# A change to a kernel

A Trainium2 kernel in raw Bass. Each change is traced through the code before it is run; then its result is given, and at the end why.

## The inputs

From the reference program:

~~~python
D_MODEL = 1024
BATCH = 1
SEQ = 512
DEPTH = 2
CHUNK = 64
N_A = DEPTH // 2
N_B = DEPTH - N_A
N_MEM = 256
MEM_HEADS = 4
MEM_HEAD_DIM = D_MODEL // 16
MEM_W = MEM_HEADS * MEM_HEAD_DIM
GM_W = D_MODEL - MEM_W
GM_GROUPS = 6
GM_GC = GM_W // GM_GROUPS
GM_CHUNK = 128
SB_W = D_MODEL - MEM_W
SB_HEAD_DIM = 64
SB_HEADS = SB_W // SB_HEAD_DIM
SB_BLOCK = 128
D_FF = 2816
EPS = 1e-6
kernel_name = "yoco_gmlp_stickbreaking_macaron_memory"
_drawn_inputs = setup_inputs
def setup_inputs(seed: int = 0) -> dict:
    key = jax.random.key(seed)
    ks = iter(jax.random.split(key, 32))
    f32 = jnp.float32
    def w(shape, fan_in):
        return jax.random.normal(next(ks), shape, f32) * (fan_in ** -0.5)
    def gain(shape):
        return 1.0 + 0.02 * jax.random.normal(next(ks), shape, f32)
    return {
        "x": jax.random.normal(next(ks), (BATCH, SEQ, D_MODEL), f32),
        "mem": jax.random.normal(next(ks), (BATCH, N_MEM, D_MODEL), f32),
        "ffn1_norm": gain((DEPTH, D_MODEL)),
        "ffn1_w_gate": w((DEPTH, D_MODEL, D_FF), D_MODEL),
        "ffn1_w_up": w((DEPTH, D_MODEL, D_FF), D_MODEL),
        "ffn1_w_down": w((DEPTH, D_FF, D_MODEL), D_FF),
        "mix_norm": gain((DEPTH, D_MODEL)),
        "ffn2_norm": gain((DEPTH, D_MODEL)),
        "ffn2_w_gate": w((DEPTH, D_MODEL, D_FF), D_MODEL),
        "ffn2_w_up": w((DEPTH, D_MODEL, D_FF), D_MODEL),
        "ffn2_w_down": w((DEPTH, D_FF, D_MODEL), D_FF),
        "mem_norm": gain((D_MODEL,)),
        "w_mem_kv": w((DEPTH, D_MODEL, 2 * MEM_W), D_MODEL),
        "a_w_in": w((N_A, D_MODEL, 2 * GM_W + MEM_W), D_MODEL),
        "a_v_norm": gain((N_A, GM_W)),
        "a_w_spatial": w((N_A, GM_GROUPS, GM_CHUNK, GM_CHUNK), GM_CHUNK),
        "a_b_spatial": gain((N_A, GM_GROUPS, GM_CHUNK)),
        "a_w_out": w((N_A, GM_W + MEM_W, D_MODEL), GM_W + MEM_W),
        "kv_norm": gain((D_MODEL,)),
        "w_kv": w((D_MODEL, 2 * SB_W), D_MODEL),
        "b_w_in": w((N_B, D_MODEL, SB_W + MEM_W), D_MODEL),
        "b_w_out": w((N_B, SB_W + MEM_W, D_MODEL), SB_W + MEM_W),
        "final_norm": gain((D_MODEL,)),
    }
def setup_inputs(seed=0):
    import zlib
    import numpy as np
    out = dict(_drawn_inputs(seed))
    spreads = {}
    factors = {'ffn1_norm': 4.786,
     'mix_norm': 3.402,
     'ffn2_norm': 6.236,
     'mem_norm': 8.0,
     'a_v_norm': 6.907,
     'a_b_spatial': 6.236,
     'kv_norm': 31.04,
     'final_norm': 7.94}
    for name, (base, spread) in spreads.items():
        noise = np.random.default_rng([zlib.crc32(name.encode()), seed]).standard_normal(out[name].shape)
        drawn = base * np.exp(spread * noise) if base else spread * noise
        out[name] = __import__('jax').numpy.asarray(drawn.astype(out[name].dtype))
    for name, factor in factors.items():
        out[name] = (out[name] * factor).astype(out[name].dtype)
    return out
~~~

## The kernel

This version passes the check below. Parts that the changes do not touch are left out, as marked.

~~~python
from contextlib import ExitStack
import concourse.bass as bass
from concourse import mybir
F32 = mybir.dt.float32
F32R = mybir.dt.float32r
I32 = mybir.dt.int32
ACT = mybir.ActivationFunctionType
ALU = mybir.AluOpType
AXX = mybir.AxisListType.X
P = 128
D = 1024
T = 512
NM = 256
FF = 2816
DK = D // P
TT = T // P
MT = NM // P
MW = 256
MH, HD = 4, 64
GW = D - MW
GK = GW // P
SH = GW // HD
# ... lines 23 to 25 left out
UC = 256
UNIT = DK * UC
PARTS = (12, 10)
assert sum(PARTS) * P == FF
class Plan:
    def __init__(self):
# ... lines 32 to 36 left out
        def ffn():
            parts = []
            for f in PARTS:
                gu = take(f)
# ... lines 41 to 43 left out
        self.mem = take(4)
        self.a_in = take(7)
        self.a_out = take(4)
        self.ffn[0].append(ffn())
        self.kv = take(6)
        self.ffn[1].append(ffn())
        self.b_in = take(4)
        self.b_out = take(4)
# ... lines 52 to 61 stand in the diff
A_AT = {0: 0, 1: 512, 2: 896, 3: 1152}
def trunk_program(nc, a, out):
    ctx = ExitStack()
    with ctx:
        at = [16512]
# ... lines 67 to 71 left out
        def place(name, shape, offset, dt=F32):
            return nc.alloc_sbuf_tensor_at(name, shape, dt, offset=offset)
        def sem(name):
            return ctx.enter_context(nc.semaphore(name))
# ... lines 76 to 81 left out
        xT = place("xT", [P, DK, T], r_x)
        u_hi = place("u_hi", [P, DK, T], r_u, F32R)
        u_lo = place("u_lo", [P, DK, T], r_u + 16384, F32R)
        mid_hi = place("mid_hi", [P, PARTS[0], T], r_mid_hi, F32R)
        mid_lo = place("mid_lo", [P, PARTS[0], T], r_mid_lo, F32R)
        raw = place("raw", [P, 2, UNIT], r_raw)
        w_hi = place("w_hi", [P, 2, UNIT], r_whi, F32R)
        w_lo = place("w_lo", [P, 2, UNIT], r_wlo, F32R)
# ... lines 90 to 94 left out
        x_in = place("x_in", [P, TT, D], r_mid_hi)
        gains_in = place("gains_in", [GAINS, P], r_mid_lo)
        m_hi = place("m_hi", [P, DK, NM], r_tok_a, F32R)
        m_lo = place("m_lo", [P, DK, NM], r_tok_a + 8192, F32R)
        mem_in = place("mem_in", [P, MT, D], r_tok_a + 16384)
# ... lines 100 to 116 left out
        l_sb = place("l_sb", [P, 2, ZW], r_u + 15360)
# ... lines 118 to 120 left out
        ident = place("ident", [P, P], region(0.5))
        ones = place("ones", [P, P], region(0.5))
        gains = place("gains", [P, GAINS], region(0.5))
        mask = place("mask", [P, ZW], region(5))
        rinv = place("rinv", [P, T], region(2))
        ssq = place("ssq", [P, T], region(2))
        r_rms = region(6)
        rms = place("rms", [P, T], r_rms)
        sq = place("sq", [P, 2, T], r_rms + 2048)
# ... lines 130 to 135 left out
        rms_col = place("rms_col", [P, TT], small + 64)
        st_v = place("st_v", [P, 2, TT], small + 96)
        r_v = place("r_v", [P, TT], small + 160)
        top = place("top", [P, 2, TT], small + 192)
        tot = place("tot", [P, 2, TT], small + 256)
# ... lines 141 to 147 stand in the diff
        s_msq, s_mrms, s_mrinv = sem("s_msq"), sem("s_mrms"), sem("s_mrinv")
        s_mnorm, s_mT = sem("s_mnorm"), sem("s_mT")
        s_m_hi, s_m_lo = sem("s_m_hi"), sem("s_m_lo")
        s_xT, s_x0 = sem("s_xT"), sem("s_x0")
        s_raw = [sem("s_raw0"), sem("s_raw1")]
        s_whi, s_wlo = sem("s_whi"), sem("s_wlo")
        s_unit, s_evac = sem("s_unit"), sem("s_evac")
        s_uhi, s_ulo = sem("s_uhi"), sem("s_ulo")
        s_sq, s_acc = sem("s_sq"), sem("s_acc")
        s_ss, s_rms, s_rinv = sem("s_ss"), sem("s_rms"), sem("s_rinv")
        s_ssc, s_rmsc, s_rcol = sem("s_ssc"), sem("s_rmsc"), sem("s_rcol")
        s_silu, s_prod, s_mhi, s_mlo = sem("s_silu"), sem("s_prod"), sem("s_mhi"), sem("s_mlo")
        s_in_ws, s_wsp, s_wsT = sem("s_in_ws"), sem("s_wsp"), sem("s_wsT")
        s_gelu, s_vsq, s_vrms, s_rv, s_vn = sem("s_gelu"), sem("s_vsq"), sem("s_vrms"), sem("s_rv"), sem("s_vn")
        s_mix, s_mixed, s_yg = sem("s_mix"), sem("s_mixed"), sem("s_yg")
        s_gyhi, s_gylo = sem("s_gyhi"), sem("s_gylo")
        s_sc, s_max, s_top, s_exp, s_tot, s_pm = (sem("s_sc"), sem("s_max"), sem("s_top"), sem("s_exp"),
                                                  sem("s_tot"), sem("s_pm"))
        s_pt, s_pmT, s_pv, s_pyhi, s_pylo = sem("s_pt"), sem("s_pmT"), sem("s_pv"), sem("s_pyhi"), sem("s_pylo")
        s_z, s_zs, s_abs, s_relu, s_em, s_ln = sem("s_z"), sem("s_zs"), sem("s_abs"), sem("s_relu"), sem("s_em"), sem("s_ln")
        s_scan, s_w, s_a, s_at, s_aT = sem("s_scan"), sem("s_w"), sem("s_a"), sem("s_at"), sem("s_aT")
        s_bv, s_byhi, s_bylo = sem("s_bv"), sem("s_byhi"), sem("s_bylo")
        s_xg, s_ft, s_out_d, s_out_a, s_out = sem("s_xg"), sem("s_ft"), sem("s_out_d"), sem("s_out_a"), sem("s_out")
        U_FFN = ((0, 2), (4, 6))
        U_MIX, U_KV = (1, 5), 3
        N_FFN = ((0, 2), (3, 5))
        N_MIX, N_FINAL = (1, 4), 6
        N_KV = 3
# ... lines 176 to 181 left out
        def rows(w):
            return w.rearrange("(k p) n -> p k n", p=P)
        def raw_v(n, k):
            return raw[:, n % 2, 0:PLAN.size[n]].rearrange("p (k n) -> p k n", k=k)
        def whi_v(n, k):
            return w_hi[:, n % 2, 0:PLAN.size[n]].rearrange("p (k n) -> p k n", k=k)
        def wlo_v(n, k):
            return w_lo[:, n % 2, 0:PLAN.size[n]].rearrange("p (k n) -> p k n", k=k)
        block = ctx.enter_context(nc.Block())
        @block.sync
# ... lines 192 to 198 stand in the diff
                    load(n + j, 0, rows(w)[:, :, j * UC:(j + 1) * UC], DK)
            def load_ffn(l, name, parts, peel=0):
                gate, up = rows(a[f"{name}_w_gate"][l]), rows(a[f"{name}_w_up"][l])
# ... lines 202 to 210 stand in the diff
                        load(gu + peel + 1, i, up[:, :, bass.ds(i * P + (f0 + peel) * P, UC)], DK)
                    peel = 0
                    with sp.Fori(0, DK // 2) as j:
                        i = j * 2
# ... lines 215 to 227 stand in the diff
            load_columns(PLAN.a_in, a_v[:, 0:2 * UC])
            sp.wait_ge(s_unit, PLAN.a_in)
            sp.dma_start(ws_in[:], a["a_w_spatial"][0].rearrange("g t s -> t g s")).then_inc(s_in_ws, 16)
            sp.dma_start(bs[:], a["a_b_spatial"][0].partition_broadcast(P)).then_inc(s_in_ws, 16)
            load_columns(PLAN.a_in + 2, a_v[:, 2 * UC:])
# ... lines 233 to 242 left out
            for t in range(TT):
                sp.wait_ge(s_out_d, t + 1)
                sp.wait_ge(s_out_a, t + 1)
                sp.dma_start(out[0, t * P:(t + 1) * P, :], y_out[:, t, :]).then_inc(s_out, 16)
            sp.wait_ge(s_out, 16 * TT)
        @block.gpsimd
        def _(pool):
            nc.gpsimd.memset(ident[:], 0.0).then_inc(s_clear, 1)
# ... lines 251 to 254 left out
            nc.gpsimd.affine_select(out=ident[:], in_=ident[:], compare_op=ALU.not_equal, fill=1.0,
                                    base=0, pattern=[[-1, P]], channel_multiplier=1).then_inc(s_const, 1)
            for i in range(TT):
                diag = mask[:, Z_AT[i] + i * P:Z_AT[i] + (i + 1) * P]
                nc.gpsimd.affine_select(out=diag, in_=diag, compare_op=ALU.is_gt, fill=-1e30,
# ... lines 260 to 268 stand in the diff
                    while n + k < end and PLAN.size[n + k] == PLAN.size[n]:
                        k += 1
                    if k > 1:
                        with pool.Fori(0, k // 2) as j:
                            i = j * 2
# ... lines 274 to 279 left out
            for h in range(SH):
                pool.wait_ge(s_scan, h + 1)
                nc.gpsimd.tensor_tensor(z_sb[:, h % 3, :], z_sb[:, h % 3, :], s_sb[h % 2][:],
                                        ALU.subtract).then_inc(s_w, 1)
            lo_until(PLAN.b_out + 2, PLAN.total)
# ... lines 285 to 293 stand in the diff
                return nc.tensor.matmul(dst, s_lo, m_hi_, start=False, stop=last)
# ... lines 295 to 309 stand in the diff
            def unit_N(n, o_hi, o_lo, tiles=TT, ready=None, middle=None):
                weights(n, 0)
                wh, wl = whi_v(n, DK), wlo_v(n, DK)
# ... lines 313 to 318 stand in the diff
                        last = three(ps[:, bank, col:col + UC], o_hi[:, k, toks], o_lo[:, k, toks],
                                     wh[:, k, :], wl[:, k, :], k == 0, k == DK - 1)
                    if t == 1 and middle:
                        middle()
                last.then_inc(s_unit, 1)
            def u_ready(event):
                def ready(k):
                    pe.wait_ge(s_ulo, DK * event + k + 1)
# ... lines 327 to 333 stand in the diff
                    for t in range(TT):
                        last = nc.tensor.matmul(ps[:, 6, t:t + 1], ssq[:, t * P:(t + 1) * P], ones[:, 0:1],
                                                start=True, stop=True)
                    last.then_inc(s_ssc, 1)
            def ffn(l, i_ffn, parts, before_down=None):
                event, norm = U_FFN[l][i_ffn], N_FFN[l][i_ffn]
                for part, (f, (gu, dn)) in enumerate(zip(PARTS, parts)):
                    first = 0
# ... lines 342 to 348 stand in the diff
                        i = j * 2
                        unit_T(gu + first, i, u_hi, u_lo)
                        unit_T(gu + first + 1, i, u_hi, u_lo)
                    if before_down:
                        before_down()
                        before_down = None
                    done = mid_base(l, i_ffn, part)
                    with pe.Fori(0, DK // 2) as j:
                        i = j * 2
                        for q in range(2):
# ... lines 359 to 372 stand in the diff
                    pe.wait_ge(s_in_x[k // 2], 16)
                if k >= 4:
                    pe.wait_ge(s_x0, k - 3)
                for t in range(TT):
# ... lines 377 to 382 stand in the diff
                pe.wait_ge(s_rms, 1)
                for b in range(DK // 2):
                    for c in range(2):
                        for m in range(MT):
                            last = nc.tensor.transpose(ps[:, 4 + b, c * NM + m * P:c * NM + (m + 1) * P],
                                                       mem_in[:, m, (2 * b + c) * P:(2 * b + c + 1) * P], ident[:])
# ... lines 389 to 396 left out
            def mem_scores(l, h):
                q, off, done = (qm_a, qm_b)[l], h % 2 * HD, MH * l + h
# ... lines 399 to 401 left out
                if done:
                    pe.wait_ge(s_exp, done)
# ... lines 404 to 408 left out
            def mem_transposes(l, h):
                done = MH * l + h
                pe.wait_ge(s_pm, done + 1)
                if done:
                    pe.wait_ge(s_pylo, done)
# ... lines 414 to 452 left out
            for g in range(GK):
                if g == 0:
                    pe.wait_ge(s_exp, MH)
                if g >= 2:
                    pe.wait_ge(s_mixed, g - 1)
                for t in range(TT):
                    last = nc.tensor.matmul(ps[:, 4 + g % 2, t * P:(t + 1) * P], val[:, t, g * P:(g + 1) * P],
# ... lines 460 to 466 stand in the diff
            def out_proj(n, ready):
                unit_T(n, 0, y_hi, y_lo, order=Y_ORDER, ready=ready)
                unit_T(n + 1, 0, y_hi, y_lo, order=Y_ORDER)
                unit_T(n + 2, 0, y_hi, y_lo, order=Y_ORDER)
                unit_T(n + 3, 0, y_hi, y_lo, order=Y_ORDER)
# ... lines 472 to 485 stand in the diff
            unit_T(n + 3, 0, u_hi, u_lo, middle=steps[4], end=steps[5])
            for step in steps[6:]:
                step()
            def q_of(h):
                c = h // 2
                return q_rest[:, c - 4, :] if c >= 4 else q_first[:, c, :]
            def sb_scores(h):
# ... lines 493 to 497 left out
                for t, k0, k in ((3, 0, 4), (1, 0, 2), (0, 0, 1), (2, 0, 1), (2, 1, 2)):
                    col = Z_AT[t] + k0 * P
# ... lines 500 to 502 left out
            def sb_transposes(h):
# ... lines 504 to 506 left out
                for k in range(TT):
                    for t in range(k, TT):
                        col = A_AT[k] + (t - k) * P
# ... lines 510 to 536 left out
            for n in range(2 * TT):
# ... lines 538 to 543 left out
                else:
                    pe.wait_ge(s_acc, ACC * (N_FINAL + 1))
                    for c in range(TT):
                        last = nc.tensor.matmul(ps[:, 7, c:c + 1], ssq[:, c * P:(c + 1) * P], ones[:, 0:1],
# ... lines 548 to 550 left out
                for c in range(TT):
                    last = nc.tensor.transpose(ps[:, OUT_BANK[n], c * P:(c + 1) * P],
                                               xg[:, TT * j + c, t * P:(t + 1) * P], ident[:])
                last.then_inc(s_ft, 1)
        @block.scalar
        def _(act):
# ... lines 557 to 567 stand in the diff
            def root_columns(done, bank=6):
                act.wait_ge(s_ssc, done + 1)
                nc.scalar.activation(rms_col[:], ps[:, bank, 0:TT], ACT.Sqrt, scale=1.0 / D,
                                     bias=eps[:]).then_inc(s_rmsc, 1)
            def chunk_out(k, i, q, gain, norm):
                if norm or k:
                    act.wait_ge(s_acc, i + (ACC * norm + k))
                act_gain = gains[:, bass.ds(i + (gain + k), 1)]
                if norm == N_FINAL:
                    nc.scalar.activation(xg[:, bass.ds(i + k, 1), :], xT[:, bass.ds(i + k, 1), :], ACT.Copy,
                                         scale=act_gain).then_inc(s_xg, 1)
                else:
                    nc.scalar.activation(u_hi[:, bass.ds(i + k, 1), :], xT[:, bass.ds(i + k, 1), :], ACT.Copy,
                                         scale=act_gain).then_inc(s_uhi, 1)
                nc.scalar.activation(sq[:, q:q + 1, :], xT[:, bass.ds(i + k, 1), :], ACT.Square).then_inc(s_sq, 1)
            def ffn(l, i_ffn, parts, next_gain, next_norm, norm, first_group=None, before_down=None):
                for part, (f, (gu, dn)) in enumerate(zip(PARTS, parts)):
                    done = mid_base(l, i_ffn, part)
                    def group(n, i, c, root_norm=None):
# ... lines 587 to 593 left out
                        for q in range(2):
                            act.wait_ge(s_prod, i + (done + c + q + 1))
                            nc.scalar.activation(mid_hi[:, bass.ds(i + (c + q), 1), :], t_mid[:, q:q + 1, :],
                                                 ACT.Copy).then_inc(s_mhi, 1)
# ... lines 598 to 607 left out
                    if part == 0 and before_down:
                        before_down()
                    def down(n, i, q, k):
                        hi(n + 2, i)
                        if part == 1:
                            act.wait_ge(s_evac, i + (n + 1))
                            chunk_out(k, i, q, next_gain, next_norm)
                    with act.Fori(0, DK // 2 - 1) as j:
                        i = j * 2
                        for q in range(2):
# ... lines 618 to 635 stand in the diff
                for m in range(MT):
                    if m:
                        act.wait_ge(s_msq, m)
                    nc.scalar.activation(mem_junk[:], mem_in[:, m, :], ACT.Square,
                                         accum_out=st_v[:, 0, m:m + 1]).then_inc(s_msq, 1)
                act.wait_ge(s_msq, MT)
                nc.scalar.activation(st_v[:, 1, 0:MT], st_v[:, 0, 0:MT], ACT.Sqrt, scale=1.0 / D,
                                     bias=eps[:]).then_inc(s_mrms, 1)
            def mem_high():
                for b in range(DK // 2):
                    act.wait_ge(s_mT, b + 1)
                    for c in range(2):
                        k = 2 * b + c
                        nc.scalar.activation(m_hi[:, k, :], ps[:, 4 + b, c * NM:(c + 1) * NM], ACT.Copy,
                                             scale=gains[:, G_MEM + k:G_MEM + k + 1]).then_inc(s_m_hi, 1)
# ... lines 651 to 656 left out
            def mem_exp(l, h):
                done = MH * l + h
                act.wait_ge(s_top, done + 1)
                if done:
                    act.wait_ge(s_pt, done)
# ... lines 662 to 666 left out
            def mem_weights_out(l, h):
                act.wait_ge(s_pt, MH * l + h + 1)
                nc.scalar.activation(pmT[:], ps[:, 6:8, :], ACT.Copy).then_inc(s_pmT, 1)
            def mem_y(l, h):
                act.wait_ge(s_pv, MH * l + h + 1)
                off = h % 2 * HD
                nc.scalar.activation(y_hi[off:off + HD, GK + h // 2, :], ps[off:off + HD, 6, :],
                                     ACT.Copy).then_inc(s_pyhi, 1)
# ... lines 675 to 697 left out
            nc.scalar.activation(st_v[:, 1, :], st_v[:, 0, :], ACT.Sqrt, scale=1.0 / GW,
                                 bias=eps[:]).then_inc(s_vrms, 1)
# ... lines 700 to 710 left out
            for g in range(GK):
                act.wait_ge(s_yg, g + 1)
                nc.scalar.activation(y_hi[:, g, :], t_gate[:, g % 2, :], ACT.Copy).then_inc(s_gyhi, 1)
# ... lines 714 to 728 left out
            for k in range(DK):
                nc.scalar.activation(u_hi[:, k, :], xT[:, k, :], ACT.Copy,
                                     scale=gains[:, G_FFN1[1] + k:G_FFN1[1] + k + 1]).then_inc(s_uhi, 1)
                if k == 2:
                    hi(n + 7)
            ffn(1, 0, PLAN.ffn[1][0], G_MIX[1], N_MIX[1], None)
            n = PLAN.b_in
            hi(n + 2)
            root(N_MIX[1])
            steps = mem_steps(1)
            for c in range(3):
                steps[2 * c]()
                hi(n + 3 + c)
                steps[2 * c + 1]()
# ... lines 743 to 755 stand in the diff
                    nc.scalar.activation(z_sb[:, g % 3, :], z_sb[:, g % 3, :], ACT.Exp).then_inc(s_a, 1)
                if 0 <= h - 3 < SH:
                    g = h - 3
                    act.wait_ge(s_at, g + 1)
# ... lines 760 to 771 stand in the diff
            act.wait_ge(s_rcol, 3)
            for t in range(TT):
                act.wait_ge(s_ft, TT + t + 1)
                nc.scalar.activation(y_out[:, t, T:], ps[:, OUT_BANK[TT + t], :], ACT.Copy,
                                     scale=rcol[:, t:t + 1]).then_inc(s_out_a, 1)
        @block.vector
        def _(dve):
            def tt(dst, x, y, op):
                return nc.vector.tensor_tensor(dst, x, y, op)
            def chunk_in(k, i, q, gain, event, norm):
                if norm != N_FINAL:
                    dve.wait_ge(s_uhi, i + (DK * event + k + 1))
                    nc.vector.scalar_tensor_tensor(
                        u_lo[:, bass.ds(i + k, 1), :], xT[:, bass.ds(i + k, 1), :],
                        gains[:, bass.ds(i + (gain + k), 1)],
                        u_hi[:, bass.ds(i + k, 1), :].bitcast(F32), ALU.mult, ALU.subtract).then_inc(s_ulo, 1)
                dve.wait_ge(s_sq, i + (DK * norm + k + 1))
                dve.wait_ge(s_acc, i + (ACC * norm + k + 1))
                tt(ssq[:], ssq[:], sq[:, q, :], ALU.add).then_inc(s_acc, 1)
            def inverse(norm):
                dve.wait_ge(s_rms, norm + 1)
                nc.vector.reciprocal(rinv[:], rms[:]).then_inc(s_rinv, 1)
                nc.vector.memset(ssq[:], 0.0).then_inc(s_acc, 1)
                dve.wait_ge(s_rinv, norm + 1)
            def inverse_columns(done):
                dve.wait_ge(s_rmsc, done + 1)
                nc.vector.reciprocal(rcol[:], rms_col[:]).then_inc(s_rcol, 1)
                dve.wait_ge(s_rcol, done + 1)
# ... lines 800 to 803 left out
            def scaled(dst, n):
                dve.wait_ge(s_unit, n + 1)
                tt(dst, pair(n), rinv[:].unsqueeze(1).to_broadcast([P, 2, T]), ALU.mult).then_inc(s_evac, 1)
            def scaled_columns(dst, n):
                dve.wait_ge(s_unit, n + 1)
                tt(dst, by_tokens(n), rcol[:].unsqueeze(2).to_broadcast([P, TT, UC]), ALU.mult).then_inc(s_evac, 1)
            def ffn(l, i_ffn, parts, next_gain, next_event, next_norm, norm, first_group=None, before_down=None):
                for part, (f, (gu, dn)) in enumerate(zip(PARTS, parts)):
                    done = mid_base(l, i_ffn, part)
                    def group(n, i, c, root_norm=None):
# ... lines 814 to 825 left out
                        for q in range(2):
                            dve.wait_ge(s_silu, i + (done + c + q + 1))
                            tt(t_mid[:, q, :], t_gate[:, q, :], t_up[:, q, :], ALU.mult).then_inc(s_prod, 1)
                        for q in range(2):
                            dve.wait_ge(s_mhi, i + (done + c + q + 1))
                            tt(mid_lo[:, bass.ds(i + (c + q), 1), :], t_mid[:, q:q + 1, :],
                               mid_hi[:, bass.ds(i + (c + q), 1), :].bitcast(F32), ALU.subtract).then_inc(s_mlo, 1)
# ... lines 833 to 843 left out
                    with dve.Fori(0, DK // 2) as j:
                        i = j * 2
                        for q in range(2):
                            n = dn + q
                            dve.wait_ge(s_unit, i + (n + 1))
                            x_k = xT[:, bass.ds(i + q, 1), :]
                            nc.vector.scalar_tensor_tensor(x_k, ps[:, n % 2 * 2:n % 2 * 2 + 1, :], 0.5, x_k,
                                                           ALU.mult, ALU.add).then_inc(s_evac, 1)
                            if part == 1:
# ... lines 853 to 866 stand in the diff
                dve.wait_ge(s_mrinv, 1)
                tt(mem_in[:], mem_in[:], r_v[:, 0:MT].unsqueeze(2).to_broadcast([P, MT, D]),
                   ALU.mult).then_inc(s_mnorm, 1)
            def mem_low():
                for k in range(DK):
                    dve.wait_ge(s_m_hi, k // 2 * 2 + 2)
                    nc.vector.scalar_tensor_tensor(m_lo[:, k, :], ps[:, 4 + k // 2, k % 2 * NM:(k % 2 + 1) * NM],
                                                   gains[:, G_MEM + k:G_MEM + k + 1], m_hi[:, k, :].bitcast(F32),
                                                   ALU.mult, ALU.subtract).then_inc(s_m_lo, 1)
            ffn(0, 0, PLAN.ffn[0][0], G_MIX[0], U_MIX[0], N_MIX[0], 0, first_group=mem_norm, before_down=mem_low)
# ... lines 877 to 885 left out
            def mem_softmax(l, h):
                done = MH * l + h
                dve.wait_ge(s_sc, done + 1)
                nc.vector.reduce_max(top[:, 0, :], ps[:, 4:6, :].rearrange("p b (h n) -> p (b h) n", h=2),
                                     AXX).then_inc(s_max, 1)
                dve.wait_ge(s_max, done + 1)
                nc.vector.tensor_scalar(top[:, 1, :], top[:, 0, :], -SCALE, None, ALU.mult).then_inc(s_top, 1)
                dve.wait_ge(s_exp, done + 1)
                nc.vector.reciprocal(tot[:, 1, :], tot[:, 0, :]).then_inc(s_tot, 1)
                dve.wait_ge(s_tot, done + 1)
                tt(pm[:], pm[:], tot[:, 1, :].unsqueeze(2).to_broadcast([P, TT, NM]), ALU.mult).then_inc(s_pm, 1)
            def mem_y(l, h):
                dve.wait_ge(s_pyhi, MH * l + h + 1)
                off = h % 2 * HD
                tt(y_lo[off:off + HD, GK + h // 2, :], ps[off:off + HD, 6, :],
                   y_hi[off:off + HD, GK + h // 2, :].bitcast(F32), ALU.subtract).then_inc(s_pylo, 1)
# ... lines 902 to 917 left out
            nc.vector.tensor_copy(ws_T[:], ps[:, 4:6, :].rearrange("p b n -> p (b n)")[:, 0:GK * P]
                                  .rearrange("p (g n) -> p g n", g=GK)).then_inc(s_wsT, 1)
# ... lines 920 to 925 left out
            tt(val[:], val[:], r_v[:].unsqueeze(2).to_broadcast([P, TT, GW]), ALU.mult).then_inc(s_vn, 1)
# ... lines 927 to 934 left out
            dve.wait_ge(s_gelu, 3 + GK)
            dve.wait_ge(s_in_ws, 32)
            def gmlp_low(g):
                dve.wait_ge(s_gyhi, g + 1)
                tt(y_lo[:, g, :], t_gate[:, g % 2, :], y_hi[:, g, :].bitcast(F32), ALU.subtract).then_inc(s_gylo, 1)
            for g in range(GK):
# ... lines 941 to 944 left out
                nc.vector.scalar_tensor_tensor(t_g, ps[:, 4 + g % 2, :].rearrange("p (t n) -> p t n", t=TT),
                                               gains[:, G_V + g:G_V + g + 1],
                                               bs[:, g:g + 1, :].to_broadcast([P, TT, P]),
                                               ALU.mult, ALU.add).then_inc(s_mixed, 1)
                dve.wait_ge(s_mixed, g + 1)
                tt(t_gate[:, g % 2, :], t_gate[:, g % 2, :], gate_T[:, g, :], ALU.mult).then_inc(s_yg, 1)
                if g:
                    gmlp_low(g - 1)
            gmlp_low(GK - 1)
            def out_proj(n, gain, event, norm):
                for c in range(4):
                    dve.wait_ge(s_unit, n + c + 1)
                    x_k = xT[:, 2 * c:2 * c + 2, :]
                    tt(x_k, pair(n + c), x_k, ALU.add).then_inc(s_evac, 1)
                    for q in range(2):
                        chunk_in(2 * c + q, 0, q, gain, event, norm)
            out_proj(PLAN.a_out, G_FFN2[0], U_FFN[0][1], N_FFN[0][1])
            ffn(0, 1, PLAN.ffn[0][1], G_KV, U_KV, N_KV, N_FFN[0][1])
            n = PLAN.kv
            inverse(N_KV)
            for c in range(3):
                scaled(kT[:, 2 * c:2 * c + 2, :], n + c)
            inverse_columns(1)
            for c in range(2):
                scaled_columns(vB[:, :, c * UC:(c + 1) * UC], n + 3 + c)
            for k in range(DK):
                dve.wait_ge(s_uhi, DK * U_FFN[1][0] + k + 1)
                nc.vector.scalar_tensor_tensor(u_lo[:, k, :], xT[:, k, :],
                                               gains[:, G_FFN1[1] + k:G_FFN1[1] + k + 1],
                                               u_hi[:, k, :].bitcast(F32), ALU.mult, ALU.subtract).then_inc(s_ulo, 1)
            scaled_columns(vB[:, :, 2 * UC:], n + 5)
            ffn(1, 0, PLAN.ffn[1][0], G_MIX[1], U_MIX[1], N_MIX[1], None)
            n = PLAN.b_in
            inverse(N_MIX[1])
# ... lines 979 to 987 left out
            for h in range(SH + 5):
                if h < SH:
# ... lines 990 to 993 left out
                    nc.vector.scalar_tensor_tensor(z, ps_z[:, 0:ZW], SCALE, mask[:], ALU.mult,
                                                   ALU.add).then_inc(s_zs, 1)
                    dve.wait_ge(s_zs, h + 1)
                    nc.vector.tensor_scalar(l.bitcast(I32), z.bitcast(I32), 0x7FFFFFFF, None,
                                            ALU.bitwise_and).then_inc(s_abs, 1)
                if 0 <= h - 1 < SH:
                    g = h - 1
                    dve.wait_ge(s_ln, g + 1)
# ... lines 1002 to 1011 left out
                if 0 <= h - 5:
# ... lines 1013 to 1015 left out
                    tt(y_lo[off:off + HD, g // 2, :], ps[off:off + HD, 6 + g % 2, :],
                       y_hi[off:off + HD, g // 2, :].bitcast(F32), ALU.subtract).then_inc(s_bylo, 1)
# ... lines 1018 to 1044 left out
~~~

## The check

Each version is built for the chip and then run in the instruction-level simulator with its race detector on. The run must end, and the outputs must be finite and agree with the reference within bounds. A version can fail by a data race, a semaphore race, a deadlock, NaN or inf, wrong values, a read of memory that it has not written, or a refusal by the build. The simulator fills memory that was never written with NaN and refuses most reads of bytes that still belong to an earlier tile. The race detector takes semaphore waits and drains, with what follows from them, as order. Queue order serves between TensorE's matmuls and transposes, except in the row-tile case below; on another engine it does not order a compute instruction's write after an earlier compute instruction's read, whatever the distance. It also counts as data races, when nothing orders them, two engines on one PSUM bank and 32-partition quadrant, reads included; two matmuls from different row tiles of one tiling mode into one bank and quadrant; and two Pool instructions in which different Q7 cores both read or both write the same 16 partitions, the cores being counted from each operand's start partition. A wait on an engine's compute instruction covers its earlier compute instructions. Most reads of SBUF or PSUM bytes last written under another tensor's name are refused, padding included.

## Change 1, to the kernel above

~~~diff
--- before.py
+++ after.py
@@ -52,10 +52,10 @@
         self.ffn[1].append(ffn())
         self.total = len(self.size)
 PLAN = Plan()
-G_MEM, G_FFN1, G_MIX, G_FFN2 = 0, (8, 40), (16, 48), (24, 56)
+G_MEM, G_FFN1, G_MIX, G_FFN2 = 8, (0, 40), (16, 48), (24, 56)
 G_KV, G_FINAL, G_V = 32, 64, 72
 GAINS = G_V + GK
-Y_ORDER = (6, 7, 0, 1, 2, 3, 4, 5)
+Y_ORDER = (0, 1, 2, 3, 6, 7, 4, 5)
 Z_AT = {3: 0, 1: 512, 0: 768, 2: 896}
 ZW = 1280
 OUT_BANK = (4, 5, 6, 1, 3, 2, 0, 4)
@@ -141,7 +141,8 @@
         ps = ctx.enter_context(nc.psum_tensor("ps", [P, 8, T], F32))
         ps_z = ps[:, 0:3, :].rearrange("p b n -> p (b n)")
         ps_t = ps[:, 3:6, :].rearrange("p b n -> p (b n)")
-        s_in_gain, s_in_mem = sem("s_in_gain"), sem("s_in_mem")
+        s_in_gain0, s_in_gain, s_in_mem = sem("s_in_gain0"), sem("s_in_gain"), sem("s_in_mem")
+        s_in_w0 = sem("s_in_w0")
         s_in_x = [sem(f"s_in_x{c}") for c in range(DK // 2)]
         s_clear, s_const = sem("s_clear"), sem("s_const")
         s_gains_T, s_gains = sem("s_gains_T"), sem("s_gains")
@@ -192,7 +193,7 @@
         def _(sp):
             def load(n, i, w, k):
                 if n >= 2:
-                    sp.wait_ge(s_wlo, i + (n - 1))
+                    sp.wait_ge(s_wlo, i * 2 + 2 * (n - 1))
                 sp.dma_start(raw_v(n, k), w).then_inc(s_raw[n % 2], 16)
             def load_columns(n, w):
                 for j in range(w.shape[1] // UC):
@@ -202,9 +203,6 @@
                 down = rows(a[f"{name}_w_down"][l])
                 f0 = 0
                 for f, (gu, dn) in zip(PARTS, parts):
-                    if peel:
-                        load(gu, 0, gate[:, :, 0:UC], DK)
-                        load(gu + 1, 0, up[:, :, 0:UC], DK)
                     with sp.Fori(0, (f - peel) // 2) as j:
                         i = j * 2
                         load(gu + peel, i, gate[:, :, bass.ds(i * P + (f0 + peel) * P, UC)], DK)
@@ -215,13 +213,32 @@
                         for q in range(2):
                             load(dn + q, i, down[:, f0:f0 + f, bass.ds(i * P + q * P, P)], f)
                     f0 += f
-            sp.dma_start(gains_in[G_MEM:G_MEM + DK, :], a["mem_norm"].rearrange("(k p) -> k p", p=P)).then_inc(s_in_gain, 16)
-            for l in range(2):
-                for g, name in ((G_FFN1, "ffn1_norm"), (G_MIX, "mix_norm"), (G_FFN2, "ffn2_norm")):
-                    sp.dma_start(gains_in[g[l]:g[l] + DK, :], a[name][l].rearrange("(k p) -> k p", p=P)).then_inc(s_in_gain, 16)
-            sp.dma_start(gains_in[G_KV:G_KV + DK, :], a["kv_norm"].rearrange("(k p) -> k p", p=P)).then_inc(s_in_gain, 16)
-            sp.dma_start(gains_in[G_FINAL:G_FINAL + DK, :], a["final_norm"].rearrange("(k p) -> k p", p=P)).then_inc(s_in_gain, 16)
-            sp.dma_start(gains_in[G_V:G_V + GK, :], a["a_v_norm"][0].rearrange("(k p) -> k p", p=P)).then_inc(s_in_gain, 16)
+            x_rows = a["x"][0].rearrange("(t p) n -> p t n", p=P)
+            def load_x(c):
+                sp.dma_start(x_in[:, :, 2 * c * P:(2 * c + 2) * P],
+                             x_rows[:, :, 2 * c * P:(2 * c + 2) * P]).then_inc(s_in_x[c], 16)
+            def load_gain(col, vector, done):
+                k = vector.shape[0] // P
+                sp.dma_start(gains_in[col:col + k, :], vector.rearrange("(k p) -> k p", p=P)).then_inc(done, 16)
+            w0 = rows(a["ffn1_w_gate"][0])[:, :, 0:UC]
+            load_gain(G_FFN1[0], a["ffn1_norm"][0], s_in_gain0)
+            load_x(0)
+            sp.dma_start(raw_v(0, DK)[:, 0:DK // 2, :], w0[:, 0:DK // 2, :]).then_inc(s_in_w0, 16)
+            load_x(1)
+            sp.dma_start(raw_v(0, DK)[:, DK // 2:, :], w0[:, DK // 2:, :]).then_inc(s_raw[0], 16)
+            load_x(2)
+            load_x(3)
+            load(1, 0, rows(a["ffn1_w_up"][0])[:, :, 0:UC], DK)
+            load_gain(G_MEM, a["mem_norm"], s_in_gain)
+            load_gain(G_MIX[0], a["mix_norm"][0], s_in_gain)
+            load_gain(G_FFN2[0], a["ffn2_norm"][0], s_in_gain)
+            load_gain(G_KV, a["kv_norm"], s_in_gain)
+            load_gain(G_FFN1[1], a["ffn1_norm"][1], s_in_gain)
+            load_gain(G_MIX[1], a["mix_norm"][1], s_in_gain)
+            load_gain(G_FFN2[1], a["ffn2_norm"][1], s_in_gain)
+            load_gain(G_FINAL, a["final_norm"], s_in_gain)
+            load_gain(G_V, a["a_v_norm"][0], s_in_gain)
+            sp.dma_start(mem_in[:], a["mem"][0].rearrange("(m p) n -> p m n", p=P)).then_inc(s_in_mem, 16)
             load_ffn(0, "ffn1", PLAN.ffn[0][0], peel=2)
             for l in range(2):
                 load_columns(PLAN.mem + 2 * l, a["w_mem_kv"][l])
@@ -260,9 +277,11 @@
                                         base=0, pattern=[[-1, P]], channel_multiplier=1).then_inc(s_const, 1)
             def lo(n, i):
                 m = PLAN.size[n]
-                pool.wait_ge(s_whi, i + (n + 1))
-                nc.gpsimd.tensor_tensor(w_lo[:, n % 2, 0:m], raw[:, n % 2, 0:m],
-                                        w_hi[:, n % 2, 0:m].bitcast(F32), ALU.subtract).then_inc(s_wlo, 1)
+                for half in range(2):
+                    part = slice(half * (m // 2), (half + 1) * (m // 2))
+                    pool.wait_ge(s_whi, i * 2 + (2 * n + half + 1))
+                    nc.gpsimd.tensor_tensor(w_lo[:, n % 2, part], raw[:, n % 2, part],
+                                            w_hi[:, n % 2, part].bitcast(F32), ALU.subtract).then_inc(s_wlo, 1)
             def lo_until(n, end):
                 while n < end:
                     k = 0
@@ -285,9 +304,11 @@
         @block.tensor
         def _(pe):
             def weights(n, i):
-                pe.wait_ge(s_wlo, i + (n + 1))
+                pe.wait_ge(s_wlo, i * 2 + (2 * n + 1))
                 if n >= 2:
                     pe.wait_ge(s_evac, i + (n - 1))
+            def second_half(n, i):
+                pe.wait_ge(s_wlo, i * 2 + (2 * n + 2))
             def three(dst, s_hi, s_lo, m_hi_, m_lo_, first, last):
                 nc.tensor.matmul(dst, s_hi, m_hi_, start=first, stop=False)
                 nc.tensor.matmul(dst, s_hi, m_lo_, start=False, stop=False)
@@ -295,15 +316,17 @@
             def unit_T(n, i, o_hi, o_lo, width=T, order=range(DK), ready=None, middle=None, end=None):
                 weights(n, i)
                 wh, wl = whi_v(n, DK), wlo_v(n, DK)
-                for c in range(2):
-                    for j, k in enumerate(order):
-                        if ready and c == 0:
-                            ready(k)
+                for j, k in enumerate(order):
+                    if j == DK // 2:
+                        if middle:
+                            middle()
+                        second_half(n, i)
+                    if ready:
+                        ready(k)
+                    for c in range(2):
                         cols = slice(c * P, (c + 1) * P)
                         last = three(ps[:, n % 2 * 2 + c, 0:width], wh[:, k, cols], wl[:, k, cols],
                                      o_hi[:, k, :], o_lo[:, k, :], j == 0, j == DK - 1)
-                    if c == 0 and middle:
-                        middle()
                 last.then_inc(s_unit, 1)
                 if end:
                     end()
@@ -313,6 +336,8 @@
                 for t in range(tiles):
                     bank, col = n % 2 * 2 + t // 2, t % 2 * UC
                     for k in range(DK):
+                        if t == 0 and k == DK // 2:
+                            second_half(n, 0)
                         if ready and t == 0:
                             ready(k)
                         toks = slice(t * P, (t + 1) * P)
@@ -327,7 +352,8 @@
                 return ready
             def sum_squares(norm, columns=False):
                 if norm == 0:
-                    pe.wait_ge(s_x0, DK)
+                    other_gains()
+                    pe.wait_ge(s_gains, 2)
                 pe.wait_ge(s_acc, ACC * (norm + 1))
                 nc.tensor.matmul(ps[:, 7, :], ones[:], ssq[:], start=True, stop=True).then_inc(s_ss, 1)
                 if columns:
@@ -342,7 +368,7 @@
                     if part == 0:
                         own = i_ffn == 1 or l == 0
                         unit_T(gu, 0, u_hi, u_lo, ready=u_ready(event),
-                               middle=(lambda: sum_squares(norm)) if own else None)
+                               end=(lambda: sum_squares(norm)) if own else None)
                         unit_T(gu + 1, 0, u_hi, u_lo)
                         first = 2
                     with pe.Fori(0, (f - first) // 2) as j:
@@ -359,14 +385,16 @@
                             weights(dn + q, i)
                             wh, wl = whi_v(dn + q, f), wlo_v(dn + q, f)
                             for c in range(f):
+                                if c == f // 2:
+                                    second_half(dn + q, i)
                                 if q == 0 and (c == 0 or c >= f - 4):
                                     pe.wait_ge(s_mlo, done + (f - 4 if c == 0 else c + 1))
                                 last = three(ps[:, (dn + q) % 2 * 2, :], wh[:, c, :], wl[:, c, :],
                                              mid_hi[:, c, :], mid_lo[:, c, :], c == 0, c == f - 1)
                             last.then_inc(s_unit, 1)
             pe.wait_ge(s_const, 1)
-            pe.wait_ge(s_in_gain, 16 * 10)
-            nc.tensor.transpose(ps[:, 7, 0:GAINS], gains_in[:], ident[0:GAINS, 0:GAINS]).then_inc(s_gains_T, 1)
+            pe.wait_ge(s_in_gain0, 16)
+            nc.tensor.transpose(ps[:, 7, 0:DK], gains_in[0:DK, :], ident[0:DK, 0:DK]).then_inc(s_gains_T, 1)
             pe.wait_ge(s_gains, 1)
             for k in range(DK):
                 if k % 2 == 0:
@@ -377,6 +405,10 @@
                     last = nc.tensor.transpose(ps[:, 4 + k % 4, t * P:(t + 1) * P],
                                                x_in[:, t, k * P:(k + 1) * P], ident[:])
                 last.then_inc(s_xT, 1)
+            def other_gains():
+                pe.wait_ge(s_in_gain, 16 * 9)
+                pe.wait_ge(s_x0, DK)
+                nc.tensor.transpose(ps[:, 7, 0:GAINS], gains_in[:], ident[0:GAINS, 0:GAINS]).then_inc(s_gains_T, 1)
             def mem_in_transposes():
                 pe.wait_ge(s_mnorm, 1)
                 pe.wait_ge(s_x0, DK)
@@ -460,7 +492,7 @@
                                             ws_T[:, g, :], start=True, stop=True)
                 last.then_inc(s_mix, 1)
             def y_ready_a(k):
-                if k == Y_ORDER[0]:
+                if k == 6:
                     pe.wait_ge(s_pylo, MH)
                 if k < GK:
                     pe.wait_ge(s_gylo, k + 1)
@@ -472,14 +504,14 @@
             out_proj(PLAN.a_out, y_ready_a)
             ffn(0, 1, PLAN.ffn[0][1])
             n = PLAN.kv
-            unit_T(n, 0, u_hi, u_lo, ready=u_ready(U_KV), middle=lambda: sum_squares(N_KV, True))
+            unit_T(n, 0, u_hi, u_lo, ready=u_ready(U_KV), end=lambda: sum_squares(N_KV, True))
             unit_T(n + 1, 0, u_hi, u_lo)
             unit_T(n + 2, 0, u_hi, u_lo)
             for c in range(3):
                 unit_N(n + 3 + c, u_hi, u_lo)
             ffn(1, 0, PLAN.ffn[1][0])
             n = PLAN.b_in
-            unit_T(n, 0, u_hi, u_lo, ready=u_ready(U_MIX[1]), middle=lambda: sum_squares(N_MIX[1]))
+            unit_T(n, 0, u_hi, u_lo, ready=u_ready(U_MIX[1]), end=lambda: sum_squares(N_MIX[1]))
             steps = mem_steps(1)
             unit_T(n + 1, 0, u_hi, u_lo, middle=steps[0], end=steps[1])
             unit_T(n + 2, 0, u_hi, u_lo, middle=steps[2], end=steps[3])
@@ -557,11 +589,18 @@
             def hi(n, i=0):
                 if n >= PLAN.total:
                     return
-                act.wait_ge(s_raw[n % 2], i * 8 + 16 * (n // 2 + 1))
+                if n == 0:
+                    act.wait_ge(s_in_w0, 16)
+                else:
+                    act.wait_ge(s_raw[n % 2], i * 8 + 16 * (n // 2 + 1))
                 if n >= 2:
                     act.wait_ge(s_unit, i + (n - 1))
                 m = PLAN.size[n]
-                nc.scalar.activation(w_hi[:, n % 2, 0:m], raw[:, n % 2, 0:m], ACT.Copy).then_inc(s_whi, 1)
+                for half in range(2):
+                    if n == 0 and half == 1:
+                        act.wait_ge(s_raw[0], 16)
+                    part = slice(half * (m // 2), (half + 1) * (m // 2))
+                    nc.scalar.activation(w_hi[:, n % 2, part], raw[:, n % 2, part], ACT.Copy).then_inc(s_whi, 1)
             def root(norm):
                 act.wait_ge(s_ss, norm + 1)
                 nc.scalar.activation(rms[:], ps[:, 7, :], ACT.Sqrt, scale=1.0 / D, bias=eps[:]).then_inc(s_rms, 1)
@@ -618,18 +657,17 @@
                             down(dn + q, i, q, q)
                     for q in range(2):
                         down(dn + DK - 2 + q, 0, q, DK - 2 + q)
-            x_rows = a["x"][0].rearrange("(t p) n -> p t n", p=P)
-            for c in range(DK // 2):
-                act.dma_start(x_in[:, :, 2 * c * P:(2 * c + 2) * P],
-                              x_rows[:, :, 2 * c * P:(2 * c + 2) * P]).then_inc(s_in_x[c], 16)
-            act.dma_start(mem_in[:], a["mem"][0].rearrange("(m p) n -> p m n", p=P)).then_inc(s_in_mem, 16)
             hi(0)
+            for k in range(DK):
+                act.wait_ge(s_x0, k + 1)
+                nc.scalar.activation(u_hi[:, k, :], xT[:, k, :], ACT.Copy,
+                                     scale=gains[:, G_FFN1[0] + k:G_FFN1[0] + k + 1]).then_inc(s_uhi, 1)
+            hi(1)
             act.wait_ge(s_const, 1)
             for k in range(DK):
-                act.wait_ge(s_x0, k + 1)
-                chunk_out(k, 0, k % 2, G_FFN1[0], 0)
-                if k == 1:
-                    hi(1)
+                if k >= 2:
+                    act.wait_ge(s_acc, k)
+                nc.scalar.activation(sq[:, k % 2, :], xT[:, k, :], ACT.Square).then_inc(s_sq, 1)
             def mem_roots():
                 act.wait_ge(s_in_mem, 16)
                 act.wait_ge(s_acc, ACC)
@@ -743,13 +781,7 @@
             for step in steps[6:]:
                 step()
             act.preload_act_table_set("natural_log_exp_and_others")
-            for h in range(SH + 4):
-                if h < SH:
-                    l = l_sb[:, h % 2, :]
-                    act.wait_ge(s_abs, h + 1)
-                    nc.scalar.activation(l, l, ACT.Exp, scale=-1.0).then_inc(s_em, 1)
-                    act.wait_ge(s_em, h + 1)
-                    nc.scalar.activation(l, l, ACT.Ln, bias=1.0).then_inc(s_ln, 1)
+            for h in range(SH + 5):
                 if 0 <= h - 2 < SH:
                     g = h - 2
                     act.wait_ge(s_w, g + 1)
@@ -760,12 +792,18 @@
                     if g >= 2:
                         act.wait_ge(s_bv, g - 1)
                     nc.scalar.activation(aT[:, g % 2, :], ps_t[:, 0:ZW], ACT.Copy).then_inc(s_aT, 1)
-                if 0 <= h - 4:
-                    g = h - 4
+                if 0 <= h - 5:
+                    g = h - 5
                     act.wait_ge(s_bv, g + 1)
                     off = g % 2 * HD
                     nc.scalar.activation(y_hi[off:off + HD, g // 2, :], ps[off:off + HD, 6 + g % 2, :],
                                          ACT.Copy).then_inc(s_byhi, 1)
+                if h < SH:
+                    l = l_sb[:, h % 2, :]
+                    act.wait_ge(s_abs, h + 1)
+                    nc.scalar.activation(l, l, ACT.Exp, scale=-1.0).then_inc(s_em, 1)
+                    act.wait_ge(s_em, h + 1)
+                    nc.scalar.activation(l, l, ACT.Ln, bias=1.0).then_inc(s_ln, 1)
             out_proj(PLAN.b_out, G_FFN2[1], N_FFN[1][1])
             ffn(1, 1, PLAN.ffn[1][1], G_FINAL, N_FINAL, N_FFN[1][1])
             root_columns(2, bank=7)
@@ -853,14 +891,25 @@
                                 chunk_in(q, i, q, next_gain, next_event, next_norm)
             nc.vector.memset(ssq[:], 0.0).then_inc(s_acc, 1)
             dve.wait_ge(s_gains_T, 1)
-            nc.vector.tensor_copy(gains[:], ps[:, 7, 0:GAINS]).then_inc(s_gains, 1)
+            nc.vector.tensor_copy(gains[:, 0:DK], ps[:, 7, 0:DK]).then_inc(s_gains, 1)
             dve.wait_ge(s_gains, 1)
             for k in range(DK + 1):
                 if k < DK:
                     dve.wait_ge(s_xT, k + 1)
                     nc.vector.tensor_copy(xT[:, k, :], ps[:, 4 + k % 4, :]).then_inc(s_x0, 1)
                 if k:
-                    chunk_in(k - 1, 0, (k - 1) % 2, G_FFN1[0], U_FFN[0][0], 0)
+                    dve.wait_ge(s_uhi, k)
+                    g = G_FFN1[0] + k - 1
+                    nc.vector.scalar_tensor_tensor(u_lo[:, k - 1, :], xT[:, k - 1, :], gains[:, g:g + 1],
+                                                   u_hi[:, k - 1, :].bitcast(F32), ALU.mult,
+                                                   ALU.subtract).then_inc(s_ulo, 1)
+            for k in range(DK):
+                dve.wait_ge(s_sq, k + 1)
+                dve.wait_ge(s_acc, k + 1)
+                tt(ssq[:], ssq[:], sq[:, k % 2, :], ALU.add).then_inc(s_acc, 1)
+            dve.wait_ge(s_gains_T, 2)
+            nc.vector.tensor_copy(gains[:, DK:], ps[:, 7, DK:GAINS]).then_inc(s_gains, 1)
+            dve.wait_ge(s_gains, 2)
             def mem_norm():
                 dve.wait_ge(s_mrms, 1)
                 nc.vector.reciprocal(r_v[:, 0:MT], st_v[:, 1, 0:MT]).then_inc(s_mrinv, 1)
~~~

### Trace

1. Hunks in diff order.
 - G_MEM and G_FFN1[0] swap columns 0 and 8 of `gains`; Y_ORDER becomes (0,1,2,3,6,7,4,5).
 - New semaphores s_in_gain0 and s_in_w0.
 - SP: `load` waits on a doubled s_wlo; the peeled loads move out of `load_ffn`. x, mem and gains loads are reissued from SP, and unit 0 is loaded in two halves.
 - Pool: `lo` works in two halves, two s_wlo increments per unit.
 - PE: `weights` waits for half 0 and `second_half` for half 1. `unit_T` swaps its c and k loops; `middle` moves to j == 4; `unit_N` and the down loop gain `second_half`.
 - PE: `sum_squares` moves from `middle` to `end`; gains are transposed in two steps through bank 7; y_ready_a tests k == 6.
 - ACT: `hi` works in halves; its DMAs go; the first u_hi loop and the squares split.
 - ACT: the attention loop is reordered, y_hi going from h-4 to h-5.
 - DVE: gains are copied in two parts; the u_lo and ssq loops split.

2. Gains rows. Does every row of `gains_in` have a writer, and does 16 * 9 match? Rows 0:8 come with s_in_gain0. On s_in_gain: mem 8:16, mix0 16:24, ffn2_0 24:32, kv 32:40, ffn1_1 40:48, mix1 48:56, ffn2_1 56:64, final 64:72, v 72:78. That is nine DMAs, 144, and with rows 0:8 it makes 78 rows, equal to GAINS. The wait is for the full sum, so a partial completion cannot satisfy it; the Trainium skill's DMA page warns that only the full count means that the data landed.

3. Bank 7. First transpose: `gains_in[0:DK, :]` with an 8x8 identity gives [128, 8] in `ps[:, 7, 0:DK]`, legal shapes. DVE waits s_gains_T 1, copies, and raises s_gains to 1. PE waits for that before the x transposes, the fourth of which (k=3) writes bank 7. The second transpose comes in `other_gains`, after `pe.wait_ge(s_x0, DK)`, so DVE's bank 7 read at k=7 is done. DVE waits s_gains_T 2 and copies columns 8:78; PE waits s_gains 2 before the ones matmul overwrites bank 7. Every cross-engine handover has a wait. The narrow K=8 transpose is also separated by these waits from any other matmul in bank 7.

4. Can that start-up stall? PE reaches `other_gains` at the end of unit 0, which needs s_wlo 1 and 2 and s_ulo 1..8. ACT: `hi(0)` needs s_in_w0 and s_raw[0] at 16; both DMAs are issued without waits. Then u_hi k waits s_x0 k+1. DVE trip k=0 copies xT 0; trip 1 copies xT 1 and waits s_uhi 1; trip 8 waits s_uhi 8. PE x transpose k=4 waits s_x0 1, k=7 waits 4. All advance. Then ACT runs `hi(1)` (raw[1], no s_unit wait) and the squares. Neither depends on `other_gains`. DVE stops at s_gains_T 2 only after its eight adds, so `sum_squares(0)` sees the memset plus eight adds; ACC = 9 is on an omitted line, but the earlier code's memset plus eight chunk adds made the same number.

5. Square slots. Square k writes sq[k%2]; for k=2 it waits s_acc 2 (memset and add 0), for k=7 it waits 7, add 5 done. DVE add k waits s_sq k+1 and s_acc k+1, covering its own previous ssq write. u_lo at trip k reads xT[k-1], ordered by `dve.wait_ge(s_uhi, k)`, which follows ACT's s_x0 wait. ACT's Copy with a gains column scale follows s_x0, and DVE had waited s_gains 1 before those copies. Later readers of columns 8 upward follow DVE work issued after `dve.wait_ge(s_gains, 2)`: `mem_high` through s_mT, which follows s_mnorm.

6. Aliases. `gains_in` shares mid_lo and `x_in` shares mid_hi. Could mid_lo be written before the second gains transpose? DVE writes it only in its ffn, after `dve.wait_ge(s_gains, 2)`. mid_hi follows s_prod, which comes later still. Both close.

7. Half counts. Unit n contributes two increments, so its halves end at 2n+1 and 2n+2. `load` n=2 waits s_wlo 2 (both halves of unit 0); at n with loop offset i, i*2 + 2(n-1). `lo` waits 2n+half+1 on s_whi, `weights` waits 2n+1. Fori steps two units, i*2 = 4 increments: agrees. s_raw[0] gets 16 for unit 0 from the second half only, so unit 2's wait of 32 still fits. Reuse of w_hi: `hi` waits s_unit n-1 before either half, and Pool's w_lo write follows s_whi, hence also unit n-2's matmuls.

8. Half boundaries. UNIT 2048 splits at 1024 = four k chunks of 256. Down with f=12: 1536 splits at 768 = 6 chunks; f=10: 640 = 5 chunks. `c == f // 2` matches. For `unit_T`, j=4 guards chunks 4..7, so the first four of the order must be 0..3; Y_ORDER now begins 0,1,2,3. Natural order is fine. `unit_N` waits at t == 0, k == 4, which covers later tiles.

9. `unit_T` interleaves c over banks n%2*2 and n%2*2+1, two banks, each with its own start at j=0 and stop at j=7. The PSUM page's zero region is one bank, so the open groups do not clear each other. `middle` runs with both groups open; the visible mem work lies in banks 4 to 7. The PE evacuation wait in `weights` is at unit start, before either bank.

10. y_ready_a: k == 6 waits s_pylo MH before chunks 6 and 7 are read (6 precedes 7 in the order); k < 6 waits s_gylo. Both out_proj uses of the order read each chunk once per unit. The second ready function is left out.

11. `sum_squares` at `end`: s_unit has been raised already. An ACT sequence such as `hi(n + 2)` then `root` needs unit n, then s_ss: PE gives both in that order before unit n+1. Evacuation of unit n needs rinv, and `weights` blocks PE on it only at n+2. No cycle. For b_in, unit n+1's `second_half` after steps[0] needs `hi(n+1)`, issued before `hi(n+2)`; unit n+3's needs `hi(n+3)`, before steps[1]. Closed.

12. Attention loop. ACT trip h: exp of h-2, aT of h-3, y_hi of h-5, then Exp/Ln of h. DVE trip h: abs h, the scan of h-1, then y_lo of h-5, which needs ACT's y_hi(h-5) of the same trip. Does ACT need anything later than that from DVE? w(h-2) follows scan h-2, in DVE trip h-1; it does not. Ln(h) needs abs(h), before DVE's byhi wait. Trip 0: only abs 0 and Ln 0. Trip 5: y_hi 0 then Ln 5. Last trip SH+4 = 16: y_hi of head 11, the last; 12 heads total.

13. A tighter loop is PE: PV of g reuses bank 6+g%2 and needs y_lo of g-2, DVE trip g+3, ACT trip g+3, after aT(g). aT(g) waits s_bv g-1, which is PV of g-2, not g. PV of g itself needs aT(g). The chain is aT(g), y_hi(g-2), y_lo(g-2), PV(g): no cycle in printed lines. PE's own loop is left out, but DVE already placed y_lo of h-5 in trip h.

14. Weighing: no fault was reached. The riskiest new access is the second gains transpose into bank 7 amid the x transposes and the sum of squares; `pe.wait_ge(s_x0, DK)` and `pe.wait_ge(s_gains, 2)` close it. The remaining risk sits in omitted loops that the reordered ACT attention trips must match. The forecast is a pass.

Verdict before the run: it passes the check (chance of passing: 85 in 100).

### Result

The version failed with a data race.

~~~text
RaceCondition: Single-core race (core 0)
WRITE(ssq_93) without proper synchronization with prior op READ(ssq_93) which is PE instruction #4225, but this WRITE is only synchronized with PE instructions through #4224.
Prior Instruction I-3430 :  PE Matmult out=[dt.float32@ps_set+3072:[[4096, 128], [1, 1]]] in=[dt.float32@ones_89_set:[[128, 128], [1, 1]], dt.float32@ssq_93_set:[[512, 128], [1, 128]]] start_tensor_calc=True stop_tensor_calc=True tile_size=(128, 128) tile_position=(0, 0) 
Current Instruction I-8049 : DVE Memset out=[dt.float32@ssq_93_set:[[512, 128], [1, 512]]] mode=Const constant=0  update:S[s_acc]++1
~~~

## Trying a fix

The `Memset` is `inverse(N_KV)` clearing `ssq`. The earlier read, PE #4225, writes one column at `ps` offset 3072 = 6 × 512, so it is the t = 0 column matmul of `sum_squares(N_KV, True)`. DVE is synchronized only through #4224, evidently the ones matmul carrying `s_ss`: `s_rms` follows `s_ss`, and the columns come after it. Formerly `middle` put them before `s_unit` of unit n, which `hi(n + 2)`, likely issued before ACT's root, waited for. The change to `end=lambda: sum_squares(N_KV, True)` moved them behind `s_unit`. The memset must follow all five readers. Issuing the columns before the ones matmul makes `s_ss` cover them for every caller; a DVE wait on `s_ssc` would need a count. Calls without columns have one reader, already covered.

~~~diff
--- before.py
+++ after.py
@@ -356,5 +356,4 @@
                     pe.wait_ge(s_gains, 2)
                 pe.wait_ge(s_acc, ACC * (norm + 1))
-                nc.tensor.matmul(ps[:, 7, :], ones[:], ssq[:], start=True, stop=True).then_inc(s_ss, 1)
                 if columns:
                     for t in range(TT):
@@ -362,4 +361,5 @@
                                                 start=True, stop=True)
                     last.then_inc(s_ssc, 1)
+                nc.tensor.matmul(ps[:, 7, :], ones[:], ssq[:], start=True, stop=True).then_inc(s_ss, 1)
             def ffn(l, i_ffn, parts, before_down=None):
                 event, norm = U_FFN[l][i_ffn], N_FFN[l][i_ffn]
~~~

The wait on `s_ss` now covers the four column matmuls, and the chain through `s_rms` carries that to the memset. Both groups still follow the same `s_acc` wait, write banks 6 and 7 as before, and keep every semaphore total, so no new wait can stall. The remaining risk is a second fault after the key-value stage, chiefly in the reordered attention trips and their left-out partners. A pass is likely. Chance of passing: 84 in 100.

The patched version passed the check.

The run confirms that with the columns issued first `s_ss` orders the memset after all five reads; the patched version was not run on a chip. This cures the fault and keeps the move to `end`. Given up is the overlap of ACT's root with the column matmuls, since `s_ss` now follows them. A DVE wait on `s_ssc`, at this call's count, before the memset in `inverse(N_KV)` would also order it; that was not run. That `hi(n + 2)` preceded root in the kv section is a guess at left-out lines.

## Why change 1 failed

The deciding rule, that a wait on an engine's compute instruction covers that instruction and its earlier compute instructions but not later ones, comes from the check's terms and the message. The Trainium skill's architecture overview calls unsynchronised access to the same memory a real hazard. Whether the memset would in fact overtake a column matmul on a chip is not settled by these runs.

The trace in hindsight. Step 11 fell short, although what it says of deadlock holds. It took "`sum_squares` at `end`: s_unit has been raised already" only as a deadlock question and concluded "No cycle". It assumed that the move left memory order intact, and treated the kv call like the others although it passes `True`. No step listed the readers of `ssq` after s_ss or set them against the memset in `inverse`. Step 5 checked the `ssq` adds at start-up only.

The printed code showed the danger: in `sum_squares` the s_ss increment stood on the first matmul and s_ssc on the last, while `inverse` waits `s_rms` alone before the memset. ACT's order in the kv section is left out, so only the message settles that no other wait before its root covered the columns. Step 14 named the wrong riskiest access: the bank 7 transposes are ordered, the kv column reads were not. It was also wrong to put the remaining risk in omitted loops. The patched version passed with the rest of the change unaltered.

To carry over. When a block of instructions moves past a semaphore increment, list every access that it issues after the increment on which a later conflicting access actually waits, directly or through other engines, including optional branches such as `columns=True`. Here a wait on unit n's `s_unit` increment no longer covers any read of the moved block, and the wait on `s_ss` covered only the first of them.
